# A change to a kernel

A Trainium2 kernel in Tile. Each change is traced through the code before it is run; then its result is given, and at the end why.

## The inputs

From the reference program:

~~~python
D_MODEL = 2048
BATCH = 1
SEQ = 512
DEPTH = 1
D_MIX = D_MODEL
POOL_WIDTH = D_MIX // 2
SSM_WIDTH = D_MIX - POOL_WIDTH
POOL_WINDOWS = (2, 4, 8, 16)
N_POOL_GROUPS = len(POOL_WINDOWS)
POOL_GROUP = POOL_WIDTH // N_POOL_GROUPS
SSM_GROUP = 16
N_SSM_GROUPS = SSM_WIDTH // SSM_GROUP
SSM_STATE = 64
PLE_DIM = 256
EPS = 1e-6
DT_MIN = 1e-3
DT_MAX = 1e-1
A_RE_MAX = -1e-4
HEAD_DIM = 128
N_HEADS_TOTAL = D_MODEL // HEAD_DIM
N_HEADS_A = N_HEADS_TOTAL // 2
N_HEADS_B = N_HEADS_TOTAL - N_HEADS_A
DIFF_QK_DIM = HEAD_DIM // 2
WIDTH_A = N_HEADS_A * HEAD_DIM
WIDTH_B = N_HEADS_B * HEAD_DIM
MIX_WIDTH = WIDTH_A + WIDTH_B
IN_PROJ_WIDTH = 3 * WIDTH_A + 3 * WIDTH_B
DILATED_PATTERNS = ((128, 1), (512, 4), (2048, 16))
D_FF = -(-8 * D_MODEL // (3 * 256)) * 256
ROPE_THETA = 10000.0
RMS_EPS = 1e-6
Q_BLOCK = 128
_drawn_inputs = setup_inputs
def setup_inputs(seed=0):
    out = dict(first_inputs(seed))
    for name, value in second_inputs(seed + 1).items():
        if name != "x":
            out[name + "_2"] = value
    return out
def setup_inputs(seed=0):
    import zlib
    import numpy as np
    out = dict(_drawn_inputs(seed))
    spreads = {}
    factors = {'norm_gain': 5.49,
     'pool_scale': 8.0,
     'a_re': 64.0,
     'a_im': 41.984,
     'log_dt': 42.064,
     'b_re': 59.024,
     'b_im': 59.128,
     'c_re': 59.432,
     'c_im': 58.4,
     'final_gain': 2.741,
     'g_pre_attn_2': 3.83,
     'g_out_a_2': 22.126,
     'lambda_k1_2': 4.821,
     'lambda_q2_2': 64.0,
     'lambda_k2_2': 64.0,
     'g_subln_b_2': 24.564,
     'g_post_attn_2': 10.019,
     'g_pre_ffn_2': 2.985,
     'g_post_ffn_2': 11.849,
     'w_ple_gate': 2.99}
    for name, (base, spread) in spreads.items():
        noise = np.random.default_rng([zlib.crc32(name.encode()), seed]).standard_normal(out[name].shape)
        drawn = base * np.exp(spread * noise) if base else spread * noise
        out[name] = __import__('jax').numpy.asarray(drawn.astype(out[name].dtype))
    for name, factor in factors.items():
        out[name] = (out[name] * factor).astype(out[name].dtype)
    return out
~~~

## The kernel

This version passes the check below. Parts that the changes do not touch are left out, as marked.

~~~python
import math
from contextlib import ExitStack
import numpy as np
import concourse.bass as bass
import concourse.tile as tile
from concourse import mybir
from concourse.masks import make_identity
F32 = mybir.dt.float32
F32R = mybir.dt.float32r
I32 = mybir.dt.int32
AF = mybir.ActivationFunctionType
ALU = mybir.AluOpType
MUL, ADD, SUB, MAX = ALU.mult, ALU.add, ALU.subtract, ALU.max
P = 128
# ... lines 15 to 28 left out
class Kernel:
    def __init__(self, ctx, tc, a, out):
# ... lines 31 to 38 left out
        self.bigp = self.low.enter_context(tc.tile_pool(name="bigp", bufs=1))
        self.mmp = pool("mmp", bufs=5, space=bass.MemoryType.PSUM)
        self.auxp = pool("auxp", bufs=3, space=bass.MemoryType.PSUM)
        self.dp = pool("dp", bufs=1, space=bass.MemoryType.DRAM)
# ... lines 43 to 46 left out
    def make_plan(self):
# ... lines 48 to 50 left out
        add = lambda segs, k0=0, nk=KT: groups.append((segs, range(k0, k0 + nk, self.KP)))
# ... lines 52 to 68 left out
        for n, (kind, b) in enumerate(self.BATCHES):
# ... lines 70 to 74 left out
            for c in (0, 1024, 0, 1024, 2048)[2 * (n > 0):]:
                c += 3072 if kind == "b" else 0
                half = [(w2, c + b * 256, 256), (w2, c + 512 + b * 256, 256)]
                if c in (3072, 4096):
                    self.paired.append(half)
# ... lines 80 to 84 left out
        g2, u2, d2 = m("w_gate_2"), m("w_up_2"), m("w_down_2")
        for n in (0, 1, 0, 1, *range(2, self.NS)):
            add([(g2, n * 256, 256), (u2, n * 256, 256)])
        for n in range(self.NS, self.NU):
            groups.append((((g2, n * 256), (u2, n * 256)), range(-8, 0)))
        for q in range(4):
            groups.append(([(d2, q * S, S)], self.down_order(q)))
# ... lines 92 to 99 left out
    def side(self, steps, ticks, least=1):
        steps = list(steps)
        self.sides.append([steps, max(len(steps) / ticks, least), 0])
# ... lines 103 to 118 left out
    def steps(g, n):
# ... lines 120 to 126 left out
    def pair(self, s):
        return self.t4p.tile([P, 2, S], F32R, tag="t4", name=self.name(s))
    def t4(self, s, shape, dt=F32):
        return self.t4p.tile(shape, dt, tag="t4", name=self.name(s))
    def t2(self, s, shape=(P, S)):
        return self.t2p.tile(list(shape), F32, tag="t2", name=self.name(s))
# ... lines 133 to 138 left out
    def aux(self, s):
        return self.auxp.tile([P, S], F32, tag="aux", name=self.name(s))
    def row(self, s):
        return self.rowp.tile([P, S], F32, tag="row", name=self.name(s))
    def dram(self, s, shape):
        return self.dp.tile(list(shape), F32, tag=s, name=s)
    def tt(self, o, x, y, op):
        self.nc.vector.tensor_tensor(o, x, y, op=op)
# ... lines 147 to 155 left out
    def split(self, pr, src):
        self.nc.scalar.copy(pr[:, 0, :], src)
# ... lines 158 to 164 left out
    def load(self):
# ... lines 166 to 169 left out
        if k0 < 0:
            v = raw.rearrange("p w (b c) -> p w b c", b=4)
            for i, (w, c0) in enumerate(segs):
                rows = lambda k: slice(k * P, k * P + P)
# ... lines 174 to 184 left out
    def halve_steps(self):
        nc, KP, n = self.nc, self.KP, self.halved
        raw, k0 = self.raw.pop(n), self.pieces[n][1]
# ... lines 188 to 195 left out
        def plain():
            for k in self.parts(n):
# ... lines 198 to 201 left out
                elif any(self.pieces[n][0] is s for s in self.paired):
                    for a in range(k.start, k.stop):
                        h, l = (t[:, a].rearrange("p (h m e) -> p h m e", h=4, m=2) for t in (hi, lo))
                        r = raw[:, a].rearrange("p (m h e) -> p h m e", h=4, m=2)
                        nc.scalar.copy(h, r)
                        self.tt(l, r, h.bitcast(F32), SUB)
                    continue
                nc.scalar.copy(h, r)
# ... lines 210 to 212 left out
    def halve_sums(self, n, raw, hi, lo):
        nc = self.nc
        t = self.sp.tile([P, 2, 3, P], F32, tag="T", bufs=2, name=self.name("T"))
# ... lines 216 to 218 left out
        def one():
            self.tt(t[:, :, 0], b(0), b(1), ADD)
            self.tt(b(1), b(1), b(2), ADD)
            nc.scalar.copy(hv, v)
        def two():
            self.tt(t[:, :, 1], t[:, :, 0], b(2), ADD)
            self.tt(t[:, :, 2], t[:, :, 1], b(3), ADD)
            nc.scalar.copy(th, t)
        self.wts[n] = (hv, lv, th, tl)
        return [one, two, lambda: self.tt(lv, v, hv.bitcast(F32), SUB), lambda: self.tt(tl, t, th.bitcast(F32), SUB)]
    def parts(self, n):
        return [slice(k, k + 1) for k in range(self.KP)] if n == 0 else [slice(0, self.KP)]
    def piece(self):
        self.prefetch(self.at + 6, self.at + 3)
        self.at += 1
        return self.wts.pop(self.at - 1)
    def gemm(self, x, tok=False, ps=None, half=None, hook=None):
        nc = self.nc
        nk = len(x)
        ps = ps or [self.mm() for _ in range(2 if tok and half is not None else 4)]
        cs = slice(0, S) if half is None else slice(half * 256, half * 256 + 256)
        def dot(i, k, a, hi, lo):
            c = slice(i * P, i * P + P)
            for j, (wt, xi) in enumerate(((hi, 0), (hi, 1), (lo, 0))):
                fl = dict(start=(k == 0 and j == 0), stop=(k == nk - 1 and j == 2))
                if tok:
                    c = slice(cs.start + i * P, cs.start + i * P + P)
# ... lines 246 to 279 left out
    def rows(self, dst, col, n):
        ps = self.aux("rows")
        for b in range(n):
            self.nc.tensor.transpose(ps[:, b * P:(b + 1) * P], col[:, b:b + 1].to_broadcast([P, P]), self.ident)
# ... lines 284 to 298 left out
        b = self.t2p.tile(list(shape), I32, tag="t2", name=self.name(tag))
# ... lines 300 to 326 left out
    def load_x(self):
        self.xt = []
        for k in range(0, KT, 2):
            t = self.t4("x", [P, 2, S])
# ... lines 331 to 344 left out
    def norm_x(self):
        ps = self.aux("norm_x")
# ... lines 347 to 350 left out
        self.r1row = self.row("r1row")
        self.rows(self.r1row, r1, 4)
    def ssm_scalars(self):
        nc, a, c = self.nc, self.a, self.const
        G = 64
        w = self.t4("ssw", [P, 14, G])
        are, aim, dt, lam, mag, ang, sn, cs, den, nre, t = (w[:, i, :] for i in range(11))
        for h in range(2):
            nc.scalar.dma_start(w[h * 64:h * 64 + 64, 0:2, :], a["aT"].rearrange("i n g -> n i g"))
        nc.scalar.dma_start(dt, a["log_dt"].to_broadcast([P, G]))
        yield
        self.exp(dt, dt, [P, G], "edt")
        yield
        self.ts(lam, are, -1e-4, ALU.min)
        self.tt(mag, lam, dt, MUL)
        self.exp(mag, mag, [P, G], "emg")
        yield
        self.tt(ang, aim, dt, MUL)
        self.trig(sn, cs, ang, [P, G], "sst")
        yield
        pr, pi = self.wide("acc1", [P, 9, G]), self.wide("acc2", [P, 9, G])
        abr, abi = pr[:, 7, :], pi[:, 7, :]
        nc.vector.memset(pr[:, 8, :], 1.0)
        nc.vector.memset(pi[:, 8, :], 0.0)
        self.tt(abr, mag, cs, MUL)
        self.tt(abi, mag, sn, MUL)
        self.tt(den, lam, lam, MUL)
        self.tt(t, aim, aim, MUL)
        self.tt(den, den, t, ADD)
        nc.vector.reciprocal(den, den)
        yield
        q = self.q = c("ssq", [P, 2, G])
        qr, qi = q[:, 0, :], q[:, 1, :]
        self.ts(nre, abr, -1.0, ADD)
        self.tt(qr, nre, lam, MUL)
        self.tt(t, abi, aim, MUL)
        self.tt(qr, qr, t, ADD)
        self.tt(qr, qr, den, MUL)
        self.tt(qi, abi, lam, MUL)
        self.tt(t, nre, aim, MUL)
        self.tt(qi, qi, t, SUB)
        self.tt(qi, qi, den, MUL)
        tmp = self.t4("sstmp", [P, 2, 4, G])
        yield
        for i, n in ((7, 1), (6, 2), (4, 4)):
            src, dst = slice(8 - n, 8), slice(8 - 2 * n, 8 - n)
            br = pr[:, i:i + 1, :].to_broadcast([P, n, G])
            bi = pi[:, i:i + 1, :].to_broadcast([P, n, G])
            t0, t1 = tmp[:, 0, :n, :], tmp[:, 1, :n, :]
            self.tt(t0, pr[:, src, :], br, MUL)
            self.tt(t1, pi[:, src, :], bi, MUL)
            self.tt(pr[:, dst, :], t0, t1, SUB)
            self.tt(t0, pr[:, src, :], bi, MUL)
            self.tt(t1, pi[:, src, :], br, MUL)
            self.tt(pi[:, dst, :], t0, t1, ADD)
        self.pr, self.pi = pr, pi
        self.a8r, self.a8i = c("a8r", [P, 2, 32]), c("a8i", [P, 2, 32])
        for h in range(2):
            p, gs = slice(h * 64, h * 64 + 64), slice(h * 32, h * 32 + 32)
            for r in range(2):
                nc.vector.tensor_copy(self.a8r[p, r, :], pr[p, 0, gs])
            self.ts(self.a8i[p, 0, :], pi[p, 0, gs], -1.0, MUL)
            nc.vector.tensor_copy(self.a8i[p, 1, :], pi[p, 0, gs])
    def ssm_tables(self):
        nc, a, q = self.nc, self.a, self.q
        G, N, CH = 64, 64, 16
        b1, b2 = self.t4("b1", [P, G, CH]), self.t4("b2", [P, G, CH])
        br, bi = a["bT"][0], a["bT"][1]
        b1, b2 = (b.rearrange("p g c -> p (g c)") for b in (b1, b2))
        nc.scalar.dma_start(b1[0:64], br)
        nc.scalar.dma_start(b1[64:128], bi)
        nc.scalar.dma_start(b2[0:64], bi)
        nc.scalar.dma_start(b2[64:128], br)
        b1, b2 = (b.rearrange("p (g c) -> p g c", c=CH) for b in (b1, b2))
        yield
        self.ts(b2[0:64], b2[0:64], -1.0, MUL)
        qr = q[:, 0, :, None].to_broadcast([P, G, CH])
        qi = q[:, 1, :, None].to_broadcast([P, G, CH])
        self.bb1, self.bb2 = self.t4("bb1", [P, G, CH]), self.t4("bb2", [P, G, CH])
        t = self.t4("bbt", [P, G, CH])
        self.tt(self.bb1, b1, qr, MUL)
        self.tt(t, b2, qi, MUL)
        self.tt(self.bb1, self.bb1, t, ADD)
        yield
        self.tt(self.bb2, b2, qr, MUL)
        self.tt(t, b1, qi, MUL)
        self.tt(self.bb2, self.bb2, t, SUB)
# ... lines 438 to 447 stand in the diff
            self.nc.sync.dma_start(d[h * 64:h * 64 + 64].rearrange("p g c -> p (g c)"), self.a["cT"][which ^ h])
        neg = d if which else d[64:128]
        self.ts(neg, neg, -1.0, MUL)
        return d
    def powers(self, dst, i0, gs, m1, m2):
        ng = gs.stop - gs.start
        shp = [P, ng, 8, 16]
        tmp = self.t4("pwt", shp)
        w = lambda t: t[:, i0:i0 + 8, gs].rearrange("p i g -> p g i")[:, :, :, None].to_broadcast(shp)
        m = lambda t: t[:, gs, None, :].to_broadcast(shp)
        self.tt(dst, w(self.pr), m(m1), MUL)
        self.tt(tmp, w(self.pi), m(m2), MUL)
        self.tt(dst, dst, tmp, ADD)
    def ssm_in_steps(self, h):
        nc = self.nc
        if h == 0:
            self.XS = self.bigp.tile([P, 64, 2, 32], F32, tag="big", name="XS")
            self.U = [None] * 4
        st = [dict() for _ in range(4)]
        gs = [slice(h * 32 + j * 8, h * 32 + j * 8 + 8) for j in range(4)]
# ... lines 468 to 482 stand in the diff
                                    st[j]["pw"][:, g4 * 4 + g].rearrange("p i c -> p (i c)"), self.ident)
            nc.scalar.copy(st[j]["wb"][:, g4 * 4:g4 * 4 + 4, :], ps.rearrange("p (g m) -> p g m", g=4))
        def uu(j):
            if h == 0:
                self.U[j] = self.t4("U", [P, 2, 8, 64])
            nc.sync.dma_start(self.U[j][:, h].rearrange("p g k -> p (g k)"),
                              self.ud[h * 4 + j].rearrange("t (c n) -> (t c) n", c=16))
        def xx(j):
            ps = self.aux("xx")
            for g in range(8):
                nc.tensor.matmul(ps[:, g * 64:(g + 1) * 64], st[j]["wb"][:, g, :], self.U[j][:, h, g, :],
                                 start=True, stop=True)
            for r in range(2):
                nc.scalar.copy(self.XS[h * 64:h * 64 + 64, :, r, j * 8:j * 8 + 8].rearrange("p k g -> p g k"),
                               ps[r * 64:r * 64 + 64, :].rearrange("p (g k) -> p g k", g=8))
# ... lines 498 to 519 stand in the diff
            XS = self.XS
            t0, t1 = self.small("sc0", 64, 2), self.small("sc1", 64, 2)
            t0, t1 = (t.rearrange("p (r g) -> p r g", r=2) for t in (t0, t1))
            s = XS[:, k - 1]
            self.tt(t1, s[:, ::-1, :], self.a8i, MUL)
            self.tt(t0, s, self.a8r, MUL)
            self.tt(t1, t1, XS[:, k], ADD)
            self.tt(XS[:, k], t0, t1, ADD)
        return [lambda k=k: (step(k), step(k + 1), step(k + 2)) for k in range(1, 64, 3)]
    def ssm_out_steps(self):
        nc = self.nc
        self.g = [None] * 8
# ... lines 532 to 563 stand in the diff
            nc.scalar.copy(st["yv", j][:, :, g4 * 64:(g4 + 1) * 64].rearrange("p i (g c) -> p g i c", g=4),
                           ps.rearrange("p (g i c) -> p g i c", g=4, i=8))
        def fin(j, s2):
            if s2 == 0:
                st["gt", j] = self.t4("g", [P, 2, S])
            gt = [st["gt", j][:, h] for h in range(2)]
            ps = self.aux("fin")
            for b in range(4):
                nc.tensor.transpose(ps[:, b * P:(b + 1) * P], st["yv", j][:, 7 - (4 * s2 + b), :], self.ident)
            for h in range(2):
                self.act(chunked(gt[h])[:, 4 * s2:4 * s2 + 4, :],
                         ps.rearrange("p (b h k) -> p b h k", h=2, k=64)[:, :, h, :], AF.Gelu_apprx_tanh)
# ... lines 576 to 586 stand in the diff
    def gates(self, n, dst):
        nc = self.nc
        for g in range(2):
            ps = self.gemm(self.X)
            for i in range(4):
                t = self.t2("gt")
                if n == 0:
                    self.tt(natural(t), chunked(ps[i]), chunked(self.r1row), MUL)
                else:
                    self.tt(t, ps[i], self.r1row, MUL)
                    self.act(t, t, AF.Silu)
                f = g * S + i * P
                nc.scalar.dma_start(dst[f:f + P, :], t)
    def pool_steps(self):
        nc = self.nc
        rc = self.const("rc", [P, 16])
        self.PX = [None] * 8
        st = {}
        def init():
            it = self.const("rci", [P, 16], I32)
            nc.gpsimd.iota(it, pattern=[[1, 16]], base=1, channel_multiplier=0)
            nc.vector.tensor_copy(rc, it)
            nc.vector.reciprocal(rc, rc)
        def load(f):
            st[f] = self.t2("pu")
            nc.sync.dma_start(st[f], self.pin[f * P:(f + 1) * P, :])
        def mean(f):
            w = 2 << (f // 2)
            u = v = st.pop(f)
            two = self.t4("pv", [P, 2, S])
            for i in range(f // 2 + 1):
                n, o = 1 << i, two[:, i % 2]
                nc.vector.tensor_copy(o[:, :n], v[:, :n])
                self.tt(o[:, n:], v[:, n:], v[:, :S - n], ADD)
                v = o
            self.tt(v[:, :w], v[:, :w], rc[:, :w], MUL)
            self.tt(v[:, :w], v[:, :w], u[:, :w], SUB)
            self.stt(v[:, w:], v[:, w:], 1.0 / w, u[:, w:], MUL, SUB)
            pr = self.PX[f] = self.pair("pl")
            nc.scalar.copy(chunked(pr[:, 0, :]), natural(v))
            self.tt(chunked(pr[:, 1, :]), natural(v), chunked(pr[:, 0, :].bitcast(F32)), SUB)
        steps = [init, lambda: load(0)]
        for f in range(8):
            if f < 7:
                steps.append(lambda f=f: load(f + 1))
            steps.append(lambda f=f: mean(f))
        return steps
    def w_pool(self):
        nc = self.nc
        for gp in range(2):
            hi, lo = self.piece()
            for i in range(4):
                g = 2 * gp + i // 2
                ps = self.mm()
                f = gp * 4 + i
                gt = self.t2("pg")
                nc.sync.dma_start(gt, self.pgate[f * P:(f + 1) * P, :])
                for k in range(2):
                    for j, (wt, xi) in enumerate(((hi, 0), (hi, 1), (lo, 0))):
                        nc.tensor.matmul(ps, wt[:, k, i * P:(i + 1) * P], self.PX[2 * g + k][:, xi, :],
                                         start=(k == 0 and j == 0), stop=(k == 1 and j == 2))
                self.stt(gt, ps, self.cols["pool_scale"][:, f:f + 1], gt, MUL, MUL)
                self.Y[f] = self.pair("ya")
                self.split(self.Y[f], gt)
            self.tick()
    def glu(self):
        nc = self.nc
        self.Y = [None] * 16
        for q in range(4):
            gts = [self.t2("sg") for _ in range(2)]
            for i in range(2):
                nc.sync.dma_start(gts[i], self.sgate[(2 * q + i) * P:(2 * q + i + 1) * P, :])
            ps = self.gemm(self.g)
            for i in range(2):
                f = 2 * q + i
                gt, sg = gts[i], self.t2("sg")
                self.act(sg, ps[2 + i], AF.Sigmoid)
                self.tt(sg, sg, gt, MUL)
                self.tt(sg, ps[i], sg, MUL)
                self.Y[8 + f] = self.pair("yb")
                self.split(self.Y[8 + f], sg)
    def w_out(self, ada):
        nc = self.nc
        self.H, self.PX = [], []
        def px(k):
            t = self.t2("p")
            nc.sync.dma_start(t, self.a["pT"][k * P:(k + 1) * P, :])
            self.PX.append(self.pair("px"))
            self.split(self.PX[k], t)
        for g in range(4):
            xs = []
            def load(f):
                xs.append(self.t2("hx"))
# ... lines 680 to 686 left out
            for i in range(4):
# ... lines 688 to 693 left out
                self.H.append(pr)
    def ple(self):
# ... lines 696 to 701 left out
        self.rrow, self.rxrow = self.row("rrow"), self.wide("rxrow")
# ... lines 703 to 718 left out
        def norm(hf):
            cs = slice(hf * 256, hf * 256 + 256)
            ps = self.aux("norm")
# ... lines 722 to 738 left out
        for g in range(4):
            ps = self.gemm(px)
            pp = self.t4("pp", [P, 2, S]), self.t4("pp", [P, 2, S])
            pp = [pp[i // 2][:, i % 2, :] for i in range(4)]
            for i in range(4):
                nc.scalar.copy(pp[i], ps[i])
                if i % 2 == 0:
                    h2 = self.t4("h2", [P, 2, S])
                self.h2.append(h2[:, i % 2, :])
                H = self.H[4 * g + i].bitcast(F32)
                self.tt(self.h2[-1], H[:, 0, :], H[:, 1, :], ADD)
            pps.append(pp)
            if g < 2:
                evict(g, self.gemm(self.H), pp, slice(0, S))
            else:
                evict(g, self.gemm(self.H, half=0), pp, slice(0, 256))
        self.mod_begin(self.H, self.h2, self.rrow, ("final_gain", "g_pre_attn_2"), 0)
        s = self.side(self.norm_steps(norm(0), 0), 32)
        for g in (2, 3):
            evict(g, self.gemm(self.H, half=1), pps[g], slice(256, S))
# ... lines 759 to 761 left out
        st = [None] * lead + [n, None, n, None, None, None, lambda: (n(), n())]
        return st + [lambda k=k: self.mod_step(k, hf) for k in range(KT)]
    def sumsq(self, acc, src, first, cs=slice(0, S), scale=1.0):
# ... lines 765 to 770 left out
    def colsum(self, ps, acc, cs=slice(0, S)):
        for n, c in enumerate(range(cs.start, cs.stop, P)):
            self.nc.tensor.matmul(ps[:, n:n + 1], acc[:, c:c + P], self.ones, start=True, stop=True)
    def ada_setup(self):
# ... lines 775 to 777 left out
        q = self.quads = self.const("quads", [P, 32])
# ... lines 779 to 781 left out
    def ada_steps(self):
        nc = self.nc
        w = self.a["w_ada_2"].rearrange("o k n -> (o k) n")
        st = {}
        def load(i):
            if i < 192 and i not in st:
                c, kp = divmod(i, 8)
                st[i] = self.t4("wa", [P, 2, S])
# ... lines 790 to 792 left out
        def step(c, kp):
# ... lines 794 to 798 left out
            acc, t = st["acc", c], st.pop(c * 8 + kp)
# ... lines 800 to 805 left out
        def turn(c):
            t = self.t2("adt")
            nc.vector.transpose(t, st.pop(("acc", c)))
            st["sum", c] = self.small("ada", 16, 2)
            nc.vector.tensor_reduce(st["sum", c], t.rearrange("p (b i) -> p b i", i=32), axis=mybir.AxisListType.X, op=ADD)
        def fin(c):
            ps = self.aux("fin")
            nc.tensor.matmul(ps[:32, :16], self.quads, st.pop(("sum", c)), start=True, stop=True)
# ... lines 814 to 817 left out
        def part(c0, c1):
            steps = []
            for c in range(c0, c1):
                for kp in range(8):
                    steps.append(lambda c=c, kp=kp: step(c, kp))
                    if kp == 1 and c > c0:
                        steps.append(lambda c=c: turn(c - 1))
                    if kp == 5 and c > c0:
                        steps.append(lambda c=c: fin(c - 1))
            return steps + [lambda: turn(c1 - 1)] + [None] * 3 + [lambda: fin(c1 - 1)]
# ... lines 828 to 834 left out
    def mod_step(self, k, hf, src=None):
        dst, x, rrow, co, sh = self.modding
        cs = slice(hf * 256, hf * 256 + 256)
# ... lines 838 to 847 left out
    def attn_tables(self):
        nc, a = self.nc, self.a
        big = self.bigp.tile([P, 8, S], F32, tag="big", name="tab")
        cosA, sinA, cosB, sinB, mult, mskA, mskB, posf = (big[:, i, :] for i in range(8))
        self.tab = (cosA, sinA, cosB, sinB, mult, mskA, mskB)
        fr = self.const("freq", [P, 2])
        nc.gpsimd.dma_start(fr, a["freq"])
        pos = self.t2p.tile([P, S], I32, tag="t2", name="pos")
        nc.gpsimd.dma_start(pos, a["positions_2"].to_broadcast([P, S]))
# ... lines 857 to 865 left out
        yi = self.t2p.tile([P, S], I32, tag="t2", name="yi")
        nc.gpsimd.iota(yi, pattern=[[-1, S]], base=384, channel_multiplier=1)
# ... lines 868 to 874 left out
        for n in (4, 16):
            self.ts(e, d, 1.0 / n, MUL, MAGIC, ADD)
            self.ts(e, e, MAGIC, SUB, float(n), MUL)
            self.tt(e, e, d, ALU.is_equal)
# ... lines 879 to 884 left out
    def lambdas(self):
        nc, a = self.nc, self.a
        v = self.t2("lam", [P, 4, 64])
        for i, n in enumerate(("lambda_q1_2", "lambda_k1_2", "lambda_q2_2", "lambda_k2_2")):
            nc.gpsimd.dma_start(v[:, i, :], a[n].to_broadcast([P, 64]))
# ... lines 890 to 898 left out
    def project(self, x, cs, sn, h):
        ps = self.gemm(x)
        o = self.qk()
        for i in range(4):
            self.nc.scalar.copy(o[i], ps[i])
        return o, self.rope(o, cs, sn, h)
    def qk(self):
        o = [self.t4("qk", [P, 2, S]) for _ in range(2)]
        return [o[i // 2][:, i % 2, :] for i in range(4)]
    def rope(self, o, cs, sn, h):
        def rope(i):
            u = self.t2("ru")
            for p in range(0, P, h):
                self.nc.scalar.copy(u[p:p + h], o[i][p ^ h:(p ^ h) + h])
# ... lines 913 to 916 left out
    def values(self, x):
        ps = self.gemm(x, tok=True)
        v = [self.t4("v", [P, 2, S]) for _ in range(2)]
        for b in range(4):
            self.nc.scalar.copy(v[b // 2][:, b % 2, :], ps[b])
        return lambda b, h: v[b // 2][:, b % 2, h * P:(h + 1) * P]
    def logits(self, qs, ks, i):
        n = (i + 1) * P
        ps = [self.aux("logits") for _ in qs]
        step = 256 if len(qs) == 2 else n
        for c in range(0, n, step):
            cs = slice(c, min(c + step, n))
# ... lines 929 to 931 left out
    def probs(self, ps, i, msk, scale, den=None):
# ... lines 933 to 943 left out
    def head_steps(self, kind, qs, ks, v, h, gain, f):
        nc = self.nc
        mult, mskA, mskB = self.tab[4:]
        st = {}
        def scores(i):
# ... lines 949 to 955 left out
            else:
                d1 = self.small("d1")
                ps = self.logits(qs, ks, i)
                p = self.probs(ps[0], i, mskB, 64.0**-0.5, den)
                p1 = self.probs(ps[1], i, mskB, 64.0**-0.5, d1)
                nc.vector.reciprocal(d1, d1)
                self.tt(d1, d1, den, MUL)
                self.ts(d1, d1, self.lam, MUL, -1.0, MUL)
                self.stt(p, p1, d1, p, MUL, ADD)
            st["p", i] = p
        def turn(i):
            p = st.pop(("p", i))
            pt = self.aux("turn")
# ... lines 969 to 971 left out
            nc.scalar.copy(st["pT", i], pt[:, :(i + 1) * P])
        def mix(i):
            pT = st.pop(("pT", i))
            po = self.aux("mix")
# ... lines 976 to 991 left out
        def last():
            os, pm = st["os"], self.aux("last")
# ... lines 994 to 1004 left out
    def attn_steps(self, kind, b, heads, q, k, v):
# ... lines 1006 to 1013 left out
        steps = []
        for n in range(len(units) + 6):
            for back, which in ((0, 0), (1, 1), (2, 2), (6, 3)):
                if 0 <= n - back < len(units) and units[n - back][which]:
                    steps.append(units[n - back][which])
        return steps[:-1] + [None] * 6 + steps[-1:]
    def attention(self):
        nc = self.nc
        cosA, sinA, cosB, sinB = self.tab[:4]
        self.mixd, self.x1d = self.dram("mixd", [D, S]), self.dram("x1d", [S, D])
# ... lines 1024 to 1042 left out
        for hf in range(2):
            cs = slice(hf * 256, hf * 256 + 256)
            for o in (q, k):
                ps = self.gemm(x, half=hf)
                for i in range(4):
                    nc.scalar.copy(o[i][:, cs], ps[i][:, cs])
# ... lines 1049 to 1078 left out
    def w_out2(self):
# ... lines 1080 to 1083 left out
        corow = [self.row("rrow")] + [self.wide(s) for s in ("rxrow", "acc1", "acc2")]
        self.side([None] * 2 + [lambda g=g: self.rows(corow[g], co[:, 4 * g:4 * g + 4], 4) for g in range(4)], 12)
        x = [[self.t4("mo", [P, 2, S]) for _ in range(2)] for _ in range(4)]
        mo = lambda b, g: x[b][g // 2][:, g % 2, :]
        ss = self.ss = self.const("ssf", [P, 2, 4, 4])
        self.x2d = self.dram("x2d", [S, D])
# ... lines 1090 to 1100 left out
        def add(b, g, st):
            o = mo(b, g)
            self.stt(o, o, st[0][:, b % 2:b % 2 + 1], st.pop((b, g)), MUL, ADD)
# ... lines 1104 to 1109 left out
        def turn(g, st):
            n = st.pop(("n", g))
            st["t"] = [self.aux("turn") for _ in range(2)]
# ... lines 1113 to 1120 left out
        def chain(hf):
            b0, st = 2 * hf, {"done": -1}
            units = [(b0 + i, g) for g in range(4) for i in range(2)]
            steps = [lambda: [load(*u, st) for u in units[:3]], None, lambda: root(0, b0, st), None]
            for n, u in enumerate(units):
                steps.append(lambda n=n, u=u: (add(*u, st), n < 5 and load(*units[n + 3], st)))
            steps += [None, lambda: root(1, b0, st), None, lambda: normed(0, b0, st), None]
            for g in range(4):
                steps += [lambda g=g: (turn(g, st), g < 3 and normed(g + 1, b0, st)), None]
                steps += [lambda k=k: mod(k, hf, st) for k in range(4 * g, 4 * g + 4)]
            s = self.side(steps, len(steps))
            def until(k):
                while st["done"] < k:
                    f = s[0].pop(0)
# ... lines 1135 to 1142 left out
        self.us = [self.dram(f"us{n}", [256, S]) for n in range(self.NU)]
        def halves():
            for hf in range(2):
                hook = chain(hf)
                for n in range(2):
                    if hf == 0:
                        evict(n + 2, self.gemm(M, tok=True, half=1), 2)
                    else:
                        self.up(n, self.gemm(F, half=0, hook=hook0 if n == 0 else None), slice(0, 256))
# ... lines 1152 to 1158 left out
            for n in range(2):
                self.up(n, self.gemm(F, half=1, hook=hook if n == 0 else None), slice(256, S))
# ... lines 1161 to 1166 left out
    def up(self, n, ps, cs=slice(0, S)):
# ... lines 1168 to 1172 left out
    def sums(self, k):
# ... lines 1174 to 1184 left out
        s12 = self.t4("s12", [P, 2, 2, 256], F32R)
        if k % 2 == 0:
            self.s3 = self.t4("s3", [P, 2, 2, 256], F32R)
            if k < 4:
                self.s4 = self.t4("s4", [P, 2, 2, 256], F32R)
        s3 = self.s3[:, k % 2]
        s4 = self.s4[:, k % 2] if k < 4 else A[:, :, 256:]
        for pr, src in ((s12, s), (s3, r[:, 0]), (s4, r[:, 1])):
            nc.scalar.copy(pr[:, 0], src)
# ... lines 1194 to 1198 left out
    def seven(self, n, todo, after):
        nc = self.nc
        ps = [(self.mm if j < 5 else lambda: self.aux("p7"))().rearrange("p (w t) -> p w t", w=2) for j in range(7)]
        c, v, w = (self.t2(x, (P, 2, 256)) for x in ("c1", "cv", "cw"))
        out = [self.t2(f"c{x}", (P, 2, 256)) for x in (11, 22, 12, 21)]
        ev = {
            0: lambda: nc.scalar.copy(c, ps[0]),
# ... lines 1206 to 1219 left out
        for k in range(8):
            W = self.take()
            steps = self.ahead() + [lambda: None] * 4
            plan = {0: steps[0], 1: steps[1], 3: steps[2], 5: steps[3]}
            for j, (part, slot) in enumerate(self.RIGHT):
# ... lines 1225 to 1235 left out
                if todo and (k > 0 or j > 0):
                    todo.pop(0)()
# ... lines 1238 to 1241 left out
    def take(self):
# ... lines 1243 to 1245 left out
        return self.wts.pop(self.at - 1)
# ... lines 1247 to 1249 left out
    def ffn(self):
# ... lines 1251 to 1257 left out
        def fetch(nload, nsplit):
# ... lines 1259 to 1267 left out
            while ready[1] < min(nsplit, len(order)):
                i = ready[1]
                if i in raws:
                    us[i] = [self.pair("u") for _ in range(2)]
                    for pr, src in zip(us[i], raws.pop(i)):
# ... lines 1273 to 1287 left out
        def gain():
            co = self.const("cogf", [P, 16])
            self.tt(co, self.mod[:, 80:96], self.cols["g_post_ffn_2"], MUL)
            self.G = [self.t4("G", [P, 2, S]) for _ in range(2)]
            for q in range(4):
                self.rows(self.G[q // 2][:, q % 2], co[:, 4 * q:4 * q + 4], 4)
# ... lines 1294 to 1298 left out
        def scale(b, q):
            self.tt(fv(b, q), fv(b, q), self.G[q // 2][:, q % 2], MUL)
        def x2_load(b):
            x2[b] = [self.t4("x2", [P, 2, S]) for _ in range(2)]
# ... lines 1303 to 1308 left out
        for q in range(4):
            if q % 2 == 0:
                for b in range(4):
                    f[b * 2 + q // 2] = self.t4("f", [P, 2, S])
# ... lines 1313 to 1316 left out
            for n in range(NU - tail):
                fetch(i + 4, i + 2)
                hi, lo = self.piece()
                u, k0 = us.pop(i) if i % NU < NU - R or q == 3 else us[i], order[i][1]
# ... lines 1321 to 1332 left out
            if q == 1:
                self.finish(ada)
                self.side(self.steps(gain(), 5) + [lambda b=b, q=q: scale(b, q) for q in range(2) for b in range(4)], 30)
            if q == 2:
                self.side([None] * 4 + [lambda b=b: scale(b, 2) for b in range(4)], 20)
        fetch(i + 4, i + 4)
        w = [self.piece() for _ in range(4)]
        u = [us.pop(i + n) for n in range(4)]
        for b in range(4):
            for n in range(4):
                for a in range(2):
                    for j, (xi, h) in enumerate(((0, 0), (1, 0), (0, 1))):
                        nc.tensor.matmul(ps[b], u[n][a][:, xi, b * P:(b + 1) * P], w[n][h][:, a, :],
                                         start=False, stop=(n == 3 and a == 1 and j == 2))
            junk = self.t2("fq")
            self.act(junk, ps[b], AF.Square, accum_out=ss[:, b, 3:4])
            self.tt(fv(b, 3), ps[b], self.G[1][:, 1], MUL)
            s1 = self.small("s", 1)
            nc.vector.tensor_reduce(s1, ss[:, b], axis=mybir.AxisListType.X, op=ADD)
            r = self.rsq(s1, 1)
            for h in range(2):
                self.stt(x2[b][h], f[2 * b + h], r, x2[b][h], MUL, ADD)
                nc.sync.dma_start(out[b * P:(b + 1) * P, h * 1024:h * 1024 + 1024], x2[b][h].rearrange("p a n -> p (a n)"))
INS = [
    "w_in", "w_pool", "log_dt", "d_skip", "w_glu", "w_out", "w_ple", "w_ple_gate", "positions_2", "w_ada_2",
    "w_in_2", "lambda_q1_2", "lambda_k1_2", "lambda_q2_2", "lambda_k2_2", "w_out_2", "w_gate_2", "w_up_2",
    "w_down_2",
]
VECS = [
    ("norm_gain", 16), ("pool_scale", 8), ("final_gain", 16), ("g_pre_attn_2", 16), ("g_post_attn_2", 16),
    ("g_pre_ffn_2", 16), ("g_post_ffn_2", 16), ("c_2", 16), ("b_ada_2", 96), ("g_out_a_2", 1), ("g_subln_b_2", 1),
]
def layouts(a):
    r = {n: a[n] for n in INS}
    r["xT"] = a["x"][0].reshape(64, 8, D).transpose(2, 1, 0).reshape(D, S)
    r["pT"] = a["p"][0, 0].T
    r["vecs"] = np.concatenate([a[n].reshape(-1, P) for n, _ in VECS]).T
    r["aT"] = np.stack([a["a_re"][0].T, a["a_im"][0].T])
    r["bT"] = np.stack([a[n][0].transpose(1, 0, 2).reshape(64, 1024) for n in ("b_re", "b_im")])
    r["cT"] = np.stack([a[n][0].transpose(2, 0, 1).reshape(64, 1024) for n in ("c_re", "c_im")])
    r["freq"] = frequencies()
    return {n: np.ascontiguousarray(v) for n, v in r.items()}
def frequencies():
    e = np.arange(P)
    f = [np.float32(10000.0) ** (-(e % h).astype(np.float32) / np.float32(h)) for h in (64, 32)]
    return np.stack(f, axis=1).astype(np.float32)
def body(ctx, tc, a, out, dbg=None):
    K = Kernel(ctx, tc, a, out)
    K.dbg = dbg
    with tc.manual_schedule(engines=ORDERED):
        blocks(K, a, dbg)
ORDERED = {mybir.EngineType.PE}
class Lazy:
    def __init__(self, tiles, order):
        self.tiles, self.order = tiles, order
    def __len__(self):
        return len(self.order)
    def __getitem__(self, k):
        return self.tiles[self.order[k]]
def blocks(K, a, dbg):
    K.setup()
    K.load_x()
    with K.tc.manual_schedule(engines={mybir.EngineType.Activation, mybir.EngineType.DVE}):
        K.scale_x(0)
        K.prefetch(4, 1)
        K.scale_x(1)
        K.scale_x(2)
        K.scale_x(3)
    K.ud = [K.dram(f"ud{f}", [8, 16 * 512]) for f in range(8)]
    def put(f, t, src):
        K.tt(t, src, K.r1row, MUL)
        K.nc.sync.dma_start(K.ud[f].rearrange("t (p k) -> p t k", k=64), chunked(t))
    norm = K.norm_x()
    s = K.side([None] * 5 + K.steps(K.ssm_scalars(), 7), 16)
    ps = K.gemm(K.X, hook=lambda k: K.scale_x(k + 4) if k + 4 < KT else None)
    first = [K.t2("u") for _ in range(4)]
    for i in range(4):
        K.nc.scalar.copy(first[i], ps[i])
    K.finish(s)
    out, halve = K.ssm_out_steps()
# ... lines 1413 to 1419 stand in the diff
    K.pin, K.pgate, K.sgate = (K.dram(n, [1024, S]) for n in ("pin", "pgate", "sgate"))
    K.ada_setup()
    K.ada = K.ada_steps()
    ada = K.ada(0, 5)
    ada = K.side(ada[:24] + [None] * 28 + ada[24:], 96, 0)
    K.gates(0, K.pin)
    K.gates(1, K.pgate)
    K.gates(2, K.sgate)
    K.finish(ssm)
    K.finish(ada)
    for f in halve:
        f()
    K.side(K.pool_steps(), 30)
    K.glu()
    K.w_pool()
    K.side([None] * 24 + [x for f in K.steps(K.attn_tables(), 7) for x in (f, None, None, None, None)], 90)
    ada = K.side(K.ada(5, 9), 48, 0)
    K.w_out(ada)
    ada = K.side(K.ada(9, 12), 60, 0)
    K.ple()
    K.finish(ada)
    K.attention()
    K.w_out2()
    K.ffn()
def kernel(**inputs):
    import concourse.bacc as bacc
    from concourse.bass_utils import run_bass_kernel_spmd
    nc = bacc.Bacc("TRN2", target_bir_lowering=False, num_devices=1)
    arrays, aps = {}, {}
    for n, v in layouts({n: np.asarray(v) for n, v in inputs.items()}).items():
        arrays[f"in_{n}_dram"] = v
        aps[n] = nc.dram_tensor(f"in_{n}_dram", v.shape, mybir.dt.from_np(v.dtype), kind="ExternalInput").ap()
    out = nc.dram_tensor("out_0_dram", (1, S, D), F32, kind="ExternalOutput").ap()
    with tile.TileContext(nc) as tc, ExitStack() as ctx:
        body(ctx, tc, aps, out)
    return run_bass_kernel_spmd(nc, [arrays], core_ids=[0]).results[0]["out_0_dram"]
~~~

## The check

Each version is built for the chip and then run in the instruction-level simulator with its race detector on. The run must end, and the outputs must be finite and agree with the reference within bounds. A version can fail by a data race, a semaphore race, a deadlock, NaN or inf, wrong values, a read of memory that it has not written, or a refusal by the build. The simulator fills memory that was never written with NaN and refuses most reads of bytes that still belong to an earlier tile. Tile gives a tile its slot at its first write; tiles of one tag take their slots in the order in which the code first writes them, while other ready work may be reordered; a deadlock over slots is found when the kernel is built.

## Change 1, to the kernel above

~~~diff
--- before.py
+++ after.py
@@ -438,10 +438,12 @@
         yield
         self.d1 = self.c_table(0)
         yield
-        self.ksb = self.t4("ksb", [P, G, CH])
-        nc.scalar.dma_start(self.ksb.rearrange("p g c -> p (g c)"), a["d_skip"].to_broadcast([P, G * CH]))
-        nc.gpsimd.affine_select(self.ksb, self.ksb, pattern=[[0, G], [-1, CH]], compare_op=ALU.is_equal,
-                                fill=0.0, base=-112, channel_multiplier=1)
+        self.dsk = self.t4("dsk", [P, 8, 2, 16])
+        for q in range(4):
+            for h in range(2):
+                nc.scalar.dma_start(self.dsk[q * 32:q * 32 + 32, :, h],
+                                    bass.AP(tensor=a["d_skip"].tensor, offset=a["d_skip"].offset + h * 512 + q * 16,
+                                            ap=[[0, 32], [64, 8], [1, 16]]))
     def c_table(self, which):
         d = self.t4("d", [P, 64, 16])
         for h in range(2):
@@ -468,15 +470,9 @@
         def pw(j):
             st[j]["pw"] = self.t4("pw", [P, 8, 8, 16])
             self.powers(st[j]["pw"], 1, gs[j], self.bb1, self.bb2)
-        def kk(j):
-            p = st[j]["pw"]
-            psk = self.aux("kk")
-            for g in range(8):
-                nc.tensor.matmul(psk[:, g * 16:(g + 1) * 16], p[:, g].rearrange("p i c -> p (i c)"),
-                                 self.d1[:, gs[j].start + g, :], start=True, stop=True)
-            self.tt(self.ksb[:, gs[j], :], psk[:, :P].rearrange("p (g c) -> p g c", g=8), self.ksb[:, gs[j], :], ADD)
-            st[j]["wb"] = self.t4("wb", [P, 8, P])
         def wb(j, g4):
+            if g4 == 0:
+                st[j]["wb"] = self.t4("wb", [P, 8, P])
             ps = self.aux("wb")
             for g in range(4):
                 nc.tensor.transpose(ps[:, g * P:(g + 1) * P],
@@ -498,22 +494,10 @@
             st[j].clear()
         steps = [lambda: pw(0)]
         for j in range(4):
-            steps += [lambda j=j: (uu(j), kk(j), wb(j, 0)), lambda j=j: wb(j, 1)]
+            steps += [lambda j=j: (uu(j), wb(j, 0)), lambda j=j: wb(j, 1)]
             if j < 3:
                 steps.append(lambda j=j: pw(j + 1))
             steps.append(lambda j=j: xx(j))
-        if h == 1:
-            def kd():
-                self.kd = self.dram("kd", [2 * P - 16, 1024])
-                z = self.t4("z", [P, 1024])
-                nc.gpsimd.memset(z, 0.0)
-                nc.gpsimd.dma_start(self.kd[P:, :], z[:P - 16, :])
-                for n in range(8):
-                    j, g4 = divmod(n, 2)
-                    nc.gpsimd.dma_start(self.kd[:P, n * P:(n + 1) * P].rearrange("p (h n) -> p h n", h=2),
-                                        self.ksb.rearrange("p (h g) c -> p h (g c)", h=2)
-                                        [:, :, (j * 8 + g4 * 4) * 16:(j * 8 + g4 * 4 + 4) * 16])
-            steps.append(kd)
         return steps
     def ssm_scan_steps(self):
         def step(k):
@@ -532,32 +516,53 @@
         st = {}
         def init():
             self.d2 = self.c_table(1)
-        def prep(j, g4):
-            T = st["T", j, g4] = self.t4("T", [P, 8, 8, 16])
-            n = 2 * j + g4
-            kd = self.kd[:P, n * P:(n + 1) * P]
-            nc.gpsimd.dma_start(T.rearrange("p i g c -> p i (g c)"),
-                                bass.AP(tensor=kd.tensor, offset=kd.offset, ap=[[1024, P], [16 * 1024, 8], [1, P]]))
-            o = st["o", j, g4] = self.t4("O", [P, 2, 4, 8, 16])
+            self.kd = self.dram("kd", [8, P, 2, 256])
+            z = self.t4("z", [P, 8, P])
+            nc.gpsimd.memset(z, 0.0)
             for h in range(2):
-                g0 = h * 32 + j * 8 + g4 * 4
-                self.powers(o[:, h], 0, slice(g0, g0 + 4), self.d1, self.d2)
-            if g4 == 0:
-                st["yv", j] = self.t4("yv", [P, 8, P])
-                for h in range(2):
-                    sx = st["sx", j, h] = self.t2("sx", [P, 8, 64])
-                    nc.vector.memset(sx[:, :, 0], 0.0)
-                    for r in range(2):
-                        nc.scalar.copy(sx[r * 64:r * 64 + 64, :, 1:64],
-                                       self.XS[h * 64:h * 64 + 64, 0:63, r, j * 8:j * 8 + 8].rearrange("p k g -> p g k"))
+                nc.gpsimd.dma_start(self.kd[:, :, h, P:].rearrange("n p e -> p n e"), z)
+            self.tt(self.dsk.rearrange("p n h c -> p (n h) c"), self.dsk.rearrange("p n h c -> p (n h) c"),
+                    self.quads[:, None, :16].to_broadcast([P, 16, 16]), MUL)
+        def tab(n):
+            o = st["o", n] = self.t4("O", [P, 2, 4, 8, 16])
+            for h in range(2):
+                self.powers(o[:, h], 0, slice(h * 32 + n * 4, h * 32 + n * 4 + 4), self.d1, self.d2)
+        def kk(n):
+            ps = self.aux("kk")
+            for h in range(2):
+                for lag0 in range(2):
+                    for q in range(4):
+                        g = h * 32 + n * 4 + q
+                        x = self.d1[:, g, :] if lag0 else st["o", n][:, h, q, 1:8].rearrange("p i c -> p (i c)")
+                        c = slice(h * P + 112, h * P + P) if lag0 else slice(h * P, h * P + 112)
+                        nc.tensor.matmul(ps[q * 32:q * 32 + 16, c], self.bb1[:, g, :], x, start=True, stop=True)
+            e = self.t2("e", [P, 2, P])
+            nc.scalar.copy(e, ps[:, :256].rearrange("p (h e) -> p h e", h=2))
+            self.tt(e[:, :, 112:], e[:, :, 112:], self.dsk[:, n], ADD)
+            nc.gpsimd.dma_start(self.kd[n, :, :, :P], e)
+            T = st["T", n] = self.t4("T", [P, 8, P])
+            kd = self.kd[n]
+            for i in range(8):
+                h, q = divmod(i, 4)
+                (nc.sync if h else nc.gpsimd).dma_start(
+                    T[:, i, :], bass.AP(tensor=kd.tensor, offset=kd.offset + h * 256 + q * 32 * 512,
+                                        ap=[[16, 8], [512, 16], [1, P]]))
+        def sx(j):
+            st["yv", j] = self.t4("yv", [P, 8, P])
+            for h in range(2):
+                sx = st["sx", j, h] = self.t2("sx", [P, 8, 64])
+                nc.vector.memset(sx[:, :, 0], 0.0)
+                for r in range(2):
+                    nc.scalar.copy(sx[r * 64:r * 64 + 64, :, 1:64],
+                                   self.XS[h * 64:h * 64 + 64, 0:63, r, j * 8:j * 8 + 8].rearrange("p k g -> p g k"))
         def mm(j, g4):
-            T, o = st.pop(("T", j, g4)), st.pop(("o", j, g4))
+            T, o = st.pop(("T", 2 * j + g4)), st.pop(("o", 2 * j + g4))
             ps = self.aux("mm")
             for gg in range(4):
                 g = g4 * 4 + gg
                 out = [ps[h * 64:h * 64 + 64, gg * P:(gg + 1) * P] for h in range(2)]
                 for h in range(2):
-                    nc.tensor.matmul(out[h], self.U[j][:, h, g, :], T[:, :, h * 4 + gg, :], start=True, stop=False)
+                    nc.tensor.matmul(out[h], self.U[j][:, h, g, :], T[:, h * 4 + gg, :], start=True, stop=False)
                 for h in range(2):
                     nc.tensor.matmul(out[h], st["sx", j, h][:, g, :], o[:, h, gg].rearrange("p i c -> p (i c)"),
                                      start=False, stop=True)
@@ -576,11 +581,14 @@
         def halve(f):
             self.g[f] = self.pair("g")
             self.split(self.g[f], st["gt", f % 4][:, f // 4])
-        steps = [init, lambda: prep(0, 0), lambda: prep(0, 1)]
+        steps = [init, None, lambda: tab(0), None, lambda: tab(1), None, lambda: tab(2), None, lambda: kk(0), None,
+                 lambda: sx(0)]
         for n in range(8):
-            if n < 6:
-                steps.append(lambda n=n: prep(n // 2 + 1, n % 2))
+            if n < 7:
+                steps.append(lambda n=n: (n < 5 and tab(n + 3), kk(n + 1)))
             steps.append(lambda n=n: mm(n // 2, n % 2))
+            if n % 2 and n < 7:
+                steps.append(lambda n=n: sx(n // 2 + 1))
             if n % 2 and n > 2:
                 steps += [lambda j=n // 2: fin(j - 1, 0), lambda j=n // 2: fin(j - 1, 1)]
         return steps + [lambda: fin(3, 0), lambda: fin(3, 1)], [lambda f=f: halve(f) for f in range(8)]
@@ -1413,7 +1421,7 @@
     n1 = lambda: next(norm, None)
     K.side([None, n1, None, n1] + [None] * 6 + [n1] + [lambda i=i: put(i, first[i], first[i]) for i in range(4)], 15)
     ssm = K.side([None] + K.steps(K.ssm_tables(), 5) + [None] * 4 + K.ssm_in_steps(0) + K.ssm_in_steps(1)
-                 + out[:1] + K.ssm_scan_steps() + [None] * 9 + out[1:], 108)
+                 + out[:1] + K.ssm_scan_steps() + out[1:], 108)
     ps = K.gemm(K.X)
     for i in range(4):
         put(4 + i, K.t2("u"), ps[i])
~~~

### Trace

1. The diff, hunk by hunk.
- `ssm_tables`: the t4 tile `ksb` and its `affine_select` go. A t4 tile `dsk` [128, 8, 2, 16] comes, filled by eight DMAs from `d_skip`.
- `ssm_in_steps`: `kk(j)` goes with its aux tile; `wb` allocates `st[j]["wb"]` when `g4 == 0`.
- The step list drops `kk(j)` and `kd`.
- `ssm_out_steps`: `init` makes `kd` [8, 128, 2, 256] in DRAM, writes zeros to its upper half, and masks `dsk` with `quads`. New `tab(n)`, `kk(n)` and `sx(j)` replace `prep`; `mm` indexes `T` as [128, 8, 128].
- The step order is rewritten.
- `blocks`: `[None] * 9` before `out[1:]` goes.

2. `dsk` load. Offset `h * 512 + q * 16`, pattern `[[0, 32], [64, 8], [1, 16]]`. Group g = h*32 + n*4 + q starts at channel 16g = 512h + 64n + 16q, which matches for n=0, q=0 (0), n=3, h=1, q=2 (736) and n=7, h=1, q=3 (1008). Destination `self.dsk[q * 32:q * 32 + 32, :, h]` is [32, 8, 16], the source's shape. All 128 partitions are filled over q = 0..3, so the mask multiply in `init` reads written bytes.

3. Is `quads` written before `init` reads it? `K.ada_setup()` comes after the `ssm` side is registered and one `gemm(K.X)`. `init` is `out[:1]`, behind one None, about five table steps, four Nones and two lists of 15: 4 × (2 steps + `xx`) + 4 `pw`. It is about the 41st step. Total steps are near 100 over 108 ticks, so `least=1` gives one a tick. The one gemm's tick count lies in left-out lines, but 40 ticks in a gemm of 16 k-tiles is unlikely. The content of `quads` is also left out; its use after a 32-block transpose in `fin` fits a mask of p % 32 == i, which makes `dsk` diagonal in c.

4. `wb(j, 0)` runs before `wb(j, 1)` and `xx(j)`, so the moved allocation serves every reader. The step list keeps that order.

5. Algebra of `kk`. `pr` index 7 is A^1, index 0 is A^8, index 8 is 1. `powers(o, 0, ...)` gives block i = A^(8-i). `o[..., 1:8]` is A^7 down to A^1, 7*16 = 112 columns, and `self.d1` in columns 112..127 is A^0. So column block b holds lag 7-b, and columns 128..255 are zeros. The T load starts at `h * 256 + q * 32 * 512` with `[[16, 8], [512, 16], [1, P]]`: row (t, c') reads kd row q*32+c' from column 16t. Output block i then has lag 7-t-i, zero once t+i > 7. With `fin` reading `7 - (4 * s2 + b)`, this is causal. For t=0, i=7 the lag is 0; for t=7, i=0 also 0; for t=7, i=7 the column is 224..239, zeros. The last column read is 112+127 = 239, inside the 256 row.

6. Operand legality of the new matmuls. `self.bb1[:, g, :]` is [128, 16], so M = 16 and the output is `ps[q * 32:q * 32 + 16, c]`. The tensor engine page of the Trainium skill has the output's start partition choose the column tile at 0/32/64/96, which holds for q = 0..3. The moving operand has 112 or 16 columns. Each matmul is its own group with `start=True, stop=True`, on disjoint columns, so clearing has-written bits harms nothing: nothing accumulates.

7. Who writes what the evacuation reads? For n=0: h=0, lag0=0, q=0 writes partitions 0..15, columns 0..111; q=3 writes 96..111; lag0=1 adds columns 112..127; h=1 does 128..255. Over all sixteen matmuls the written partitions are 0..15, 32..47, 64..79 and 96..111. Then:
`nc.scalar.copy(e, ps[:, :256].rearrange("p (h e) -> p h e", h=2))`
It reads all 128 partitions. Partitions 16..31, 48..63, 80..95 and 112..127 are written by no instruction on this tile. Is there a memset of `ps`, or a matmul with 32 stationary columns? `kk` has neither; `ps = self.aux("kk")` goes straight to the matmuls.

8. Could the written bits of the whole quadrant cover this? The PSUM page of the Trainium skill says that on inactive partitions of a written quadrant the bit becomes set and the data is untouched. The bytes therefore still hold what an earlier tile left. The aux pool has three slots, all used long before by `norm_x`, `rows`, `wb` and `xx`, whose tiles wrote all 128 partitions (`wb` transposes fill [128, 512]). So in `kk(0)` the copy reads 64 partitions × 256 columns that belong to an earlier aux tile. The simulator refuses such a read; had the slot been fresh, the bytes would be NaN.

9. Does it matter that those rows are dead later? They pass into `e`, into `kd[n, :, :, :P]`, and the T loads take only rows q*32 + 0..15. So values would be unaffected, yet the refusal concerns the read itself. The `dsk` add on rows 16..31 does not write them beforehand either: it follows the copy.

10. Remaining places. `kd` zeros: `kd[:, :, h, P:]` rearranged to [128, 8, 128] matches `z`, and the T loads follow both writers through Tile's DRAM tile, provided the hand-built `bass.AP` is traced by its tensor, as the old T load also required. The T load's destination is [128, 128] and its source [8, 16, 128]: equal counts of 16384, differing shapes. Every other printed DMA matches in shape; whether the builder accepts this is not shown, so a build refusal stays possible.

11. Slot order: `tab(0..2)`, `kk(0)`, `sx(0)`, then `kk(n+1)` before `mm`. `mm(0)` pops T 0 and o 0; `tab(n+3)` runs for n < 5, reaching tab 7; `kk(7)` runs at n=6. Every key exists before its pop. `sx(1)` follows `mm` with n=1 and precedes n=2. At most four O tiles and two T tiles live, with `bb1`, `d1`, `d2` and `dsk` held in t4 through `kk(7)`; the t4 count is left out, so a slot deadlock can be neither formed nor excluded.

12. Weighing. The unwritten-partition read in `kk(0)` is certain on every schedule, if the build finishes. A shape refusal in the T DMA or a t4 deadlock would come earlier, but rests on unseen rules and lines. The forecast is a refused read in the copy of `ps[:, :256]`.

Verdict before the run: it reads memory that it has not written, or goes out of bounds (chance of passing: 13 in 100).

### Result

The version read memory that it had not written, or went out of bounds.

~~~text
RuntimeError: Attempt to read data for psum tensor kk_483_2598 (id: 52) accessed memory that's potentially conflicting with
  - wb_274_1628 (line 140, 
~~~

## Trying a fix

Steps 7 and 8 found it: kk_483_2598 is the aux tile whose copy reads 128 partitions after the matmuls wrote 64, and wb_274_1628 is an earlier aux tile still owning bytes there. Line 140 stands in that entry, where the message is cut. Zeroing the tile's 256 columns supplies them.

~~~diff
--- before.py
+++ after.py
@@ -530,4 +530,5 @@
         def kk(n):
             ps = self.aux("kk")
+            nc.vector.memset(ps[:, :256], 0.0)
             for h in range(2):
                 for lag0 in range(2):
~~~

The memset covers exactly the bytes the copy reads. Each matmul starts its own group, so it overwrites the zeros and leaves the other partitions at zero. No tile is added, and the build already got past the T loads and the slots. A new wait of the tensor engine on the vector engine in the three-slot aux pool is a small risk; a wrong value or race behind the first fault is the larger one, though the recounted algebra holds. Chance of passing: 83 in 100.

The patched version passed the check.

The run confirms the cause: with the memset, every byte that the copy reads has a writer in the same tile, and the refusal is gone. The patch only quiets the check: the copy still reads all 128 partitions, and the rows that the memset supplies are never fetched by the T loads, so the outputs do not depend on them. The wrong value or race that the forecast feared did not show. The patched version was not run on a chip. The patch adds a wait: the matmuls of each `kk` come after a vector memset, and half of the zeroed partitions are overwritten again. The printed lines show no second place to mend.

## Why change 1 failed

The deciding rule is the one given with the check: most reads of bytes that still belong to an earlier tile are refused, this copy's among them, whether or not the values are used later.

The removed `kk` read `psk[:, :P]` safely, because its stationary operand had 8 × 16 = 128 columns and so wrote all partitions.

A chip would likely not be harmed (not run). The PSUM page of the Trainium skill says inactive partitions keep their old data, and those rows reach only `e` and `kd` rows that the T loads never fetch.

The trace in hindsight. The forecast was right, and steps 7 and 8 decided it.

Step 3, "two lists of 15", is false. 4 × 3 + 4 is 16, so with five table steps `init` is the 43rd step, not "about the 41st".

Step 6, "on disjoint columns", is false across q. The sixteen matmuls use four column ranges, each shared by four matmuls in different quadrants.

Step 11 has `d2` held through `kk(7)`, which is false. `kk` does not read `d2`; its last reader is `tab(7)`, which runs at n = 4, before `kk(7)` at n = 6.

Step 3's order of `quads`, step 8's account of `norm_x` and step 11's t4 count rested on left-out lines. The T load's shapes and step 11's slot doubt are settled for the builder and simulator, since the patched version keeps both and passes.

To carry over. When a change narrows a matmul's stationary operand below the partitions its PSUM evacuation reads, list the partitions written and compare them with those copied. For this check, rows that are dead later still count as read.
